# Slot management of the 4 KiB and 4.5 KiB SBUF work tiles, from hand-numbered single-buffer tags to two shared multi-buffer tags

A Trainium2 kernel in Tile, reviewed for correctness before it was run.

## The reference

~~~python
import jax, jax.numpy as jnp
from jax import lax
import numpy as np
D_MODEL = 1024
BATCH = 1
SEQ = 1024
DEPTH = 1
MIX_WIDTH = D_MODEL
POOL_WIDTH = MIX_WIDTH // 2
POOL_WINDOWS = (2, 4, 8, 16)
N_POOL_GROUPS = len(POOL_WINDOWS)
POOL_GROUP = POOL_WIDTH // N_POOL_GROUPS
NA_WIDTH = MIX_WIDTH - POOL_WIDTH
NA_HEAD_DIM = 64
NA_HEADS = NA_WIDTH // NA_HEAD_DIM
GRID_W = 64
WIN_ROWS = 8
WIN_COLS = 16
COL_BLOCK = 16
COL_BAND = 2 * WIN_COLS
N_COL_BLOCKS = GRID_W // COL_BLOCK
D_FF = 4 * D_MODEL
IN_WIDTH = POOL_WIDTH + 3 * NA_WIDTH
EPS = 1e-6
kernel_name = "hybrid_pool_neighbourhood_attn_block"
def rmsnorm(x, g):
    x32 = x.astype(jnp.float32)
    y = x32 * lax.rsqrt(jnp.mean(jnp.square(x32), axis=-1, keepdims=True) + EPS)
    return y.astype(x.dtype) * g
def pool_mixer(u, w_pool, pool_scale):
    B, T, _ = u.shape
    u32 = u.astype(jnp.float32)
    cs = jnp.concatenate([jnp.zeros((B, 1, POOL_WIDTH), jnp.float32),
                          jnp.cumsum(u32, axis=1)], axis=1)
    t = jnp.arange(T)
    outs = []
    for gi, w in enumerate(POOL_WINDOWS):
        sl = slice(gi * POOL_GROUP, (gi + 1) * POOL_GROUP)
        lo = jnp.clip(t - w // 2, 0, T)
        hi = jnp.clip(t - w // 2 + w, 0, T)
        cs_g = cs[:, :, sl]
        win_sum = jnp.take(cs_g, hi, axis=1) - jnp.take(cs_g, lo, axis=1)
        mean = win_sum / (hi - lo).astype(jnp.float32)[None, :, None]
        outs.append(mean - u32[:, :, sl])
    pooled = jnp.stack(outs, axis=2).astype(u.dtype)
    mixed = jnp.einsum('btgc,gcd->btgd', pooled, w_pool)
    return mixed.reshape(B, T, POOL_WIDTH) * pool_scale
def neighbourhood_attention(q, k, v, rpb):
    B, T, H, dh = q.shape
    rows = T // GRID_W
    kr = min(WIN_ROWS, rows)
    scale = dh ** -0.5
    def to_grid(a):
        return a.reshape(B, rows, GRID_W, H, dh).transpose(0, 3, 1, 2, 4)
    q_g, k_g, v_g = to_grid(q), to_grid(k), to_grid(v)
    cols = np.arange(GRID_W)
    c0 = np.clip(cols - WIN_COLS // 2, 0, GRID_W - WIN_COLS)
    band_start = np.clip(np.arange(N_COL_BLOCKS) * COL_BLOCK - WIN_COLS // 2, 0, GRID_W - COL_BAND)
    key_cols = band_start[:, None] + np.arange(COL_BAND)
    q_cols = (np.arange(N_COL_BLOCKS) * COL_BLOCK)[:, None] + np.arange(COL_BLOCK)
    qc0 = c0[q_cols][:, :, None]
    kc = key_cols[:, None, :]
    col_ok = (kc >= qc0) & (kc < qc0 + WIN_COLS)
    dc_idx = np.clip(kc - q_cols[:, :, None] + WIN_COLS - 1, 0, 2 * WIN_COLS - 2)
    bias_c = rpb[:, :, dc_idx]
    col_ok_b = jnp.asarray(col_ok)[:, :, None, :]
    def row_block(r):
        r0 = jnp.clip(r - kr // 2, 0, rows - kr)
        k_rows = lax.dynamic_slice_in_dim(k_g, r0, kr, axis=2)
        v_rows = lax.dynamic_slice_in_dim(v_g, r0, kr, axis=2)
        k_band = jnp.take(k_rows, key_cols, axis=3)
        v_band = jnp.take(v_rows, key_cols, axis=3)
        q_row = lax.dynamic_index_in_dim(q_g, r, axis=2, keepdims=False)
        q_row = q_row.reshape(B, H, N_COL_BLOCKS, COL_BLOCK, dh)
        s = jnp.einsum('bhjqd,bhijkd->bhjqik', q_row, k_band).astype(jnp.float32) * scale
        dr_idx = r0 + jnp.arange(kr) - r + (WIN_ROWS - 1)
        bias = jnp.take(bias_c, dr_idx, axis=1).transpose(0, 2, 3, 1, 4)
        s = s + bias[None].astype(jnp.float32)
        s = jnp.where(col_ok_b, s, -jnp.inf)
        p = jax.nn.softmax(s.reshape(B, H, N_COL_BLOCKS, COL_BLOCK, kr * COL_BAND), axis=-1)
        p = p.reshape(B, H, N_COL_BLOCKS, COL_BLOCK, kr, COL_BAND).astype(v.dtype)
        o = jnp.einsum('bhjqik,bhijkd->bhjqd', p, v_band)
        return o.reshape(B, H, GRID_W, dh)
    out = lax.map(row_block, jnp.arange(rows))
    return out.transpose(1, 0, 3, 2, 4).reshape(B, T, H * dh)
def setup_inputs(seed: int = 0) -> dict:
    key = jax.random.key(seed)
    ks = jax.random.split(key, 12)
    f32 = jnp.float32
    x = jax.random.normal(ks[0], (BATCH, SEQ, D_MODEL), f32)
    norm_mix_g = 1.0 + 0.02 * jax.random.normal(ks[1], (DEPTH, D_MODEL), f32)
    w_in = jax.random.normal(ks[2], (DEPTH, D_MODEL, IN_WIDTH), f32) * D_MODEL ** -0.5
    w_pool = jax.random.normal(ks[3], (DEPTH, N_POOL_GROUPS, POOL_GROUP, POOL_GROUP), f32) * POOL_GROUP ** -0.5
    pool_scale = 1.0 + 0.1 * jax.random.normal(ks[4], (DEPTH, POOL_WIDTH), f32)
    rpb = 0.5 * jax.random.normal(ks[5], (DEPTH, NA_HEADS, 2 * WIN_ROWS - 1, 2 * WIN_COLS - 1), f32)
    w_out = jax.random.normal(ks[6], (DEPTH, MIX_WIDTH, D_MODEL), f32) * MIX_WIDTH ** -0.5
    norm_mlp_g = 1.0 + 0.02 * jax.random.normal(ks[7], (DEPTH, D_MODEL), f32)
    w_up = jax.random.normal(ks[8], (DEPTH, D_MODEL, D_FF), f32) * D_MODEL ** -0.5
    w_down = jax.random.normal(ks[9], (DEPTH, D_FF, D_MODEL), f32) * D_FF ** -0.5
    final_g = 1.0 + 0.02 * jax.random.normal(ks[10], (D_MODEL,), f32)
    return {"x": x, "norm_mix_g": norm_mix_g, "w_in": w_in, "w_pool": w_pool,
            "pool_scale": pool_scale, "rpb": rpb, "w_out": w_out,
            "norm_mlp_g": norm_mlp_g, "w_up": w_up, "w_down": w_down,
            "final_g": final_g}
def reference(x, norm_mix_g, w_in, w_pool, pool_scale, rpb, w_out,
              norm_mlp_g, w_up, w_down, final_g):
    B, T, _ = x.shape
    for l in range(DEPTH):
        h = rmsnorm(x, norm_mix_g[l])
        proj = h @ w_in[l]
        u = proj[..., :POOL_WIDTH]
        q, k, v = jnp.split(proj[..., POOL_WIDTH:], 3, axis=-1)
        q = q.reshape(B, T, NA_HEADS, NA_HEAD_DIM)
        k = k.reshape(B, T, NA_HEADS, NA_HEAD_DIM)
        v = v.reshape(B, T, NA_HEADS, NA_HEAD_DIM)
        a = pool_mixer(u, w_pool[l], pool_scale[l])
        b = neighbourhood_attention(q, k, v, rpb[l])
        x = x + jnp.concatenate([a, b], axis=-1) @ w_out[l]
        h = rmsnorm(x, norm_mlp_g[l])
        x = x + jnp.square(jax.nn.relu(h @ w_up[l])) @ w_down[l]
    return rmsnorm(x, final_g)
_drawn_inputs = setup_inputs
def setup_inputs(seed=0):
    import zlib
    import numpy as np
    out = dict(_drawn_inputs(seed))
    spreads = {}
    factors = {'norm_mix_g': 4.407, 'norm_mlp_g': 3.445, 'final_g': 2.916}
    for name, (base, spread) in spreads.items():
        noise = np.random.default_rng([zlib.crc32(name.encode()), seed]).standard_normal(out[name].shape)
        drawn = base * np.exp(spread * noise) if base else spread * noise
        out[name] = __import__('jax').numpy.asarray(drawn.astype(out[name].dtype))
    for name, factor in factors.items():
        out[name] = (out[name] * factor).astype(out[name].dtype)
    return out
~~~

## The kernel before

This version deadlocked:

~~~text
DeadlockException: Deadlock detected!
Tile vhl_1232 (needed by I-1233, InstTensorCopy from kernel.py::96) is waiting for a slot of tag 'k4_9' of pool 'k4' (bufs=1); all of that tag's slots are held by bt_857.
Tile wraw_2027 (needed by I-2028, InstDMACopy from kernel.py::159) is waiting for a slot of tag 'k4_6' of pool 'k4' (bufs=1); all of that tag's slots are held by vhl_1576.
Tile pth_1530 (needed by I-1531, InstTensorCopy from kernel.py::96) is waiting for a slot of tag 'pth' (without tag= or offset=, a tile's tag is its name) of pool 'sp' (bufs=2); all of that tag's slots are held by pth_1456, pth_1494.
Tile wraw_2222 (needed by I-2223, InstDMACopy from kernel.py::159) is waiting for a slot of tag 'k4_0' of pool 'k4' (bufs=1); all of that tag's slots are held by vhl_1766.
Tile ps_T_1608 (needed by I-1609, InstMatmult from kernel.py::462) is waiting for a slot of tag 'T' of pool 'psum' (bufs=2); all of that tag's slots are held by ps_T_1526, ps_T_1564.
Tile s_1710 (needed by I-1712, InstCustomDveAnt from kernel.py::441) is waiting for a slot of tag 's' (without tag= or offset=, a tile's tag is its name) of pool 'sp' (bufs=4); all of that tag's slots are held by s_1523, s_1561, s_1605, s_1677.
Tile vhl_1930 (needed by I-1931, InstTensorCopy from kernel.py::96) is waiting for a slot of tag 'k4_5' of pool 'k4' (bufs=1); all of that tag's slots are held by mx_1549.
[cut]
~~~

Parts that the change does not touch are left out, as marked.

~~~python
from contextlib import ExitStack
import concourse.bass as bass
import concourse.tile as tile
from concourse import mybir
from concourse.masks import make_identity
from concourse._compat import with_exitstack
F32 = mybir.dt.float32
F32R = mybir.dt.float32r
AF = mybir.ActivationFunctionType
ALU = mybir.AluOpType
PSUM = bass.MemoryType.PSUM
DRAM = bass.MemoryType.DRAM
P = 128
T = 1024
D = 1024
DFF = 4096
NC8 = 8
HALF = 512
WINDOWS = (2, 4, 8, 16)
GW = 64
EPS = 1e-6
BIG = 1e30
BANDS = ((0, 24, 0), (8, 32, 1), (24, 32, 1), (40, 24, 2))
WIDTHS = (24, 32, 24)
WOFF = (0, 24, 56)
WSUM = 80
KR = 12
NPAIR = 16
NARROW, WIDE = 12, 4
PAD = 72
EARLY = 2
LOADS, CUTS, STAGGERED = 10, 4, 4
@with_exitstack
def block_kernel(ctx, tc, x, norm_mix_g, w_in, w_pool, pool_scale, rpb, w_out,
# ... lines 35 to 41 left out
    w_up = w_up[0]
    w_down = w_down[0]
    out = out[0]
    const = ctx.enter_context(tc.tile_pool(name="const", bufs=1))
    dram = ctx.enter_context(tc.tile_pool(name="dram", bufs=1, space=DRAM))
    psum = ctx.enter_context(tc.tile_pool(name="psum", bufs=2, space=PSUM))
    small = ctx.enter_context(tc.tile_pool(name="small", bufs=4))
    pad = ctx.enter_context(tc.tile_pool(name="pad", bufs=1))
    pad.tile([P, PAD], F32, name="padding")
    ka = ctx.enter_context(tc.tile_pool(name="ka", bufs=2, side="right", reuse_waits="tile"))
    k2 = ctx.enter_context(tc.tile_pool(name="k2", bufs=4, side="right"))
    first = ExitStack()
    kb = first.enter_context(tc.tile_pool(name="kb", bufs=2, side="right"))
    k4 = first.enter_context(tc.tile_pool(name="k4", bufs=1, side="right"))
    def bank(tag):
        return psum.tile([P, 512], F32, tag=tag, name=f"ps_{tag}")
    def t2(name, dt=F32):
        return k2.tile([P, 512], dt, tag="k2", name=name)
    turn4 = [0, 0, 0]
    slot_of, free4 = {}, []
    def at4(i, name, dt=F32, n=1024):
        t = k4.tile([P, n if i < NARROW else 1152], dt, tag=f"k4_{i}", name=name)
        t = t if i < NARROW else t[:, :n]
        slot_of[id(t)] = i, t
        return t
    def t4(name, dt=F32):
        i = turn4[0] % NARROW
        turn4[0] += 1
        return at4(i, name, dt)
    def t4w(name, k=1):
        i = NARROW + 2 * (k - 1) + turn4[k] % 2
        turn4[k] += 1
        return at4(i, name, n=1040)
    def take4(name, dt=F32):
        return at4(free4.pop(0), name, dt)
    def give4(*ts):
        for t in ts:
            free4.append(slot_of[id(t)][0])
    def t16(pool, name):
        return pool.tile([P, 4096], F32R, tag="k16", name=name)
    def r32(ap):
        return ap.bitcast(F32)
    ident = const.tile([P, P], F32, name="ident")
    make_identity(nc, ident)
    mhalf = const.tile([P, 1], F32, name="mhalf")
    nc.gpsimd.memset(mhalf, -0.5)
    psc = const.tile([P, 4], F32, name="psc")
    ef = const.tile([P, 4, 16], F32, name="ef")
    for g, w in enumerate(WINDOWS):
        for t in range(w // 2):
            nc.gpsimd.memset(ef[:, g, t:t + 1], w / (t + w // 2))
        for i in range(w // 2 - 1):
            nc.gpsimd.memset(ef[:, g, 8 + i:9 + i], w / (w - 1 - i))
    def split(hi, lo, src, lo_eng=None):
        nc.scalar.copy(out=hi, in_=src)
        (lo_eng or nc.vector).tensor_tensor(out=lo, in0=src, in1=r32(hi), op=ALU.subtract)
    def rstd(ssq):
        ms = small.tile([P, 1], F32, tag="ms", name="ms")
        if len(ssq) == 2:
            nc.gpsimd.tensor_scalar(out=ms, in0=ssq[0], scalar1=ssq[1], scalar2=EPS,
                                    op0=ALU.add, op1=ALU.add)
        else:
            nc.gpsimd.tensor_scalar(out=ms, in0=ssq[0], scalar1=EPS, scalar2=None, op0=ALU.add)
        rs = small.tile([P, 1], F32, tag="rs", name="rs")
        nc.gpsimd.tensor_tensor(out=rs, in0=ms, in1=mhalf, op=ALU.pow)
        return rs
    def sumsq(src, scratch):
        ssq = small.tile([P, 1], F32, tag="ssq", name="ssq")
        nc.scalar.activation(out=scratch, in_=src, func=AF.Square, scale=D ** -0.5, accum_out=ssq)
        return ssq
    def normed(src, gs, hn):
        n = D // len(gs)
        cuts = [slice(k * n, (k + 1) * n) for k in range(len(gs))]
        rs = rstd([sumsq(src[:, c], hn[:, c]) for c in cuts])
        for c, g in zip(cuts, gs):
            nc.vector.scalar_tensor_tensor(out=hn[:, c], in0=src[:, c], scalar=rs, in1=g,
                                           op0=ALU.mult, op1=ALU.mult)
    def transposed(hn, hi, lo, t0, tags):
        for g in range(2):
            pt = bank(tags[g])
            for k in range(4):
                c = 4 * g + k
                nc.tensor.transpose(pt[:, k * P:(k + 1) * P], hn[:, c * P:(c + 1) * P], ident)
            split(hi[g][:, :, t0:t0 + P], lo[g][:, :, t0:t0 + P],
                  pt.rearrange("p (k t) -> p k t", k=4))
# ... lines 127 to 134 left out
    def step(k):
        if later and k % 4 == 0:
            later.pop(0)()
    def flush():
        while later:
            later.pop(0)()
    def run(steps):
        for k, _ in enumerate(steps):
            step(k)
    def quads(ts):
        return [t.rearrange("p (c t) -> p c t", c=4) for t in ts]
    vd = dram.tile([T, HALF], F32, name="vd")
    ad = dram.tile([T, D], F32, name="ad")
    di = dram.tile([8, 5, 16, KR, WSUM], F32, name="di")
    df = dram.tile([8, 8, 16, 8, WSUM], F32, name="df")
    x2 = dram.tile([T, D], F32, name="x2")
    us = [dram.tile([NPAIR, P, HALF], F32, name=f"us{i}") for i in range(7)]
    def pieces(hi, lo, src, n, eng=None):
        w = src.shape[1] // n
        for k in range(n):
            sl = slice(k * w, (k + 1) * w)
            later.append(lambda sl=sl: split(hi[:, sl], lo[:, sl], src[:, sl], lo_eng=eng))
    def fetch(col):
        raw = t4("wraw").rearrange("p (c n) -> p c n", c=NC8)
        nc.sync.dma_start(out=raw, in_=w_in[:, col:col + P].rearrange("(c p) n -> p c n", p=P))
        wh = t4("wh", F32R).rearrange("p (c n) -> p c n", c=NC8)
        wl = t4("wl", F32R).rearrange("p (c n) -> p c n", c=NC8)
        return wh, wl, raw
    hh, hl = zip(*[quads([t16(k, "hh"), t16(k, "hl")]) for k in (ka, kb)])
    with ExitStack() as pv:
        vp = pv.enter_context(tc.tile_pool(name="vp", bufs=1))
        hp_ = pv.enter_context(tc.tile_pool(name="hn", bufs=2))
        wvh = vp.tile([P, NC8, HALF], F32R, name="wvh")
        wvl = vp.tile([P, NC8, HALF], F32R, name="wvl")
        gb = vp.tile([P, D], F32, name="gb")
        ones = vp.tile([1, P], F32, name="ones")
        grow = vp.tile([1, D], F32, name="grow")
        xts, raws = [], []
        def load_x(tt, parts=1):
            xt = t4("xt")
            n = D // parts
            for k in range(parts):
                nc.sync.dma_start(out=xt[:, k * n:(k + 1) * n],
                                  in_=x[tt * P:(tt + 1) * P, k * n:(k + 1) * n])
            xts.append(xt)
        tb = pv.enter_context(tc.tile_pool(name="tb", bufs=1))
        p0 = tb.tile([8, 15, 72], F32, name="p0")
        strip = tb.tile([P, 15, 32], F32, name="strip")
        nc.gpsimd.memset(ones, 1.0)
        nc.vector.memset(p0, 0.0)
        nc.scalar.dma_start(out=grow, in_=norm_mix_g)
        load_x(0, 2)
        for i in range(4):
            raw = at4(NARROW + i, "wvraw").rearrange("p (c n) -> p c n", c=2)
            nc.sync.dma_start(out=raw, in_=w_in[2 * i * P:2 * (i + 1) * P, 1536:2048]
                              .rearrange("(c p) n -> p c n", p=P))
            raws.append(raw)
            if i == 1:
                load_x(1)
        nc.sync.dma_start(out=p0[:, :, 32:63], in_=rpb)
        with nc.allow_non_contiguous_dma(reason="512 scales"):
            nc.sync.dma_start(out=psc, in_=pool_scale.rearrange("o (g p) -> p (o g)", p=P))
        for tt in range(2, NC8):
            load_x(tt)
        gps = [bank("O") for _ in range(2)]
        for nh, ps in enumerate(gps):
            nc.tensor.matmul(ps, ones, grow[:, nh * HALF:(nh + 1) * HALF], start=True, stop=True)
        def norm_x(tt):
            hn = hp_.tile([P, D], F32, tag="hn", name="hn")
            normed(xts[tt], gps if tt == 0 else [gb], hn)
            return hn
        def project_v(tt):
            tsl = slice(tt * P, (tt + 1) * P)
            ps = bank("pp")
            for c in range(NC8):
                g, k = divmod(c, 4)
                run(three(ps, hh[g][:, k, tsl], hl[g][:, k, tsl], wvh[:, c, :], wvl[:, c, :],
                          c == 0, c == NC8 - 1))
            vs = t2("vs")
            nc.scalar.copy(out=vs, in_=ps)
# ... lines 215 to 219 left out
        for b in range(16):
            nc.sync.dma_start(out=strip[8 * b:8 * b + 8], in_=p0[:, :, 39 - b:71 - b])
        for c in range(NC8):
            split(wvh[:, c, :], wvl[:, c, :], raws[c // 2][:, c % 2, :])
        tf = tb.tile([P, 15, WSUM], F32, name="tf")
        ti = tb.tile([P, 16, WSUM], F32, name="ti")
        def build_tables():
            nc.vector.memset(ti, BIG)
            for jt in range(3):
                w, o = WIDTHS[jt], WOFF[jt]
                so = 8 if jt == 0 else 0
                nc.vector.tensor_copy(out=tf[:, :, o:o + w], in_=strip[:, :, so:so + w])
                def keep(lo, hi, cm, cs, base):
# ... lines 233 to 239 left out
                elif jt == 1:
                    keep(0, 32, -1, 8, 7)
                    keep(0, 32, 1, -8, 120)
                else:
                    keep(0, 8, -1, 8, 7)
                    keep(0, 24, 1, -8, 120)
# ... lines 246 to 255 left out
        for o in order:
            if isinstance(o, str):
                cols += [512 + int(o[1]) * P, 1024 + int(o[1]) * P]
            else:
                cols.append(o * P)
        weights = [fetch(cols.pop(0))]
        def loaded():
            flush()
            w = weights.pop(0)
            if weights:
                pieces(*weights[0], 2, nc.gpsimd)
            if cols:
                weights.append(fetch(cols.pop(0)))
            return w
        hn = norm_x(1)
        for tt in range(NC8):
            if tt + 1 < NC8:
                transposed(hn, hh, hl, (tt + 1) * P, ("S", "T"))
            if tt + 2 < NC8:
                hn = norm_x(tt + 2)
            project_v(tt)
            if tt == 3:
                build_tables()
            if tt == 3:
                weights.append(fetch(cols.pop(0)))
            if tt == 5:
                pieces(*weights[0], 2, nc.gpsimd)
                flush()
            if tt == 5:
                store_tables()
    def project(w, pss, chunks=range(NC8), blocked=False):
        for th, ps in pss:
            sl = slice(th * HALF, (th + 1) * HALF)
            for c in chunks:
                g, k = divmod(c, 4)
                ah, al = hh[g][:, k, sl], hl[g][:, k, sl]
                if blocked:
                    ah = ah.rearrange("p (r j c) -> p j r c", r=8, j=4)
                    al = al.rearrange("p (r j c) -> p j r c", r=8, j=4)
                yield from three(ps, w[0][:, c, :], w[1][:, c, :], ah, al, c == 0, c == NC8 - 1)
    mixed = {}
    def pool_group(g, loaded):
        w = WINDOWS[g]
        wgt = loaded()
        u = t4w("u")
        nc.gpsimd.memset(u[:, 0:8], 0.0)
        nc.gpsimd.memset(u[:, 1032:1040], 0.0)
        for th in range(2):
            ps = bank("pp")
            yield from project(wgt, [(th, ps)])
            nc.scalar.copy(out=u[:, 8 + th * HALF:8 + (th + 1) * HALF], in_=ps)
        wg = k2.tile([P, 512], F32, tag="k2", name="wr")[:, :P]
        nc.sync.dma_start(out=wg, in_=w_pool[g])
        wgs = k2.tile([P, 512], F32R, tag="k2", name="wgs")
        plh, pll = [], []
        sums = [u, t4w("ps0", 2)]
        def first():
            nc.vector.tensor_tensor(out=sums[1][:, 1:1040], in0=u[:, 0:1039], in1=u[:, 1:1040], op=ALU.add)
        def double(k, lo, hi):
            s, d = sums[-1], t4w("ps1", 2)
            nc.vector.tensor_tensor(out=d[:, lo:hi], in0=s[:, lo - k:hi - k], in1=s[:, lo + k:hi + k], op=ALU.add)
            sums.append(d)
        def mean():
            s = sums[-1]
            nl, nr = w // 2, w // 2 - 1
            nc.vector.tensor_tensor(out=s[:, 8:8 + nl], in0=s[:, 8:8 + nl], in1=ef[:, g, 0:nl], op=ALU.mult)
            if nr:
                nc.vector.tensor_tensor(out=s[:, 1032 - nr:1032], in0=s[:, 1032 - nr:1032],
                                        in1=ef[:, g, 8:8 + nr], op=ALU.mult)
            nc.vector.scalar_tensor_tensor(out=u[:, 8:1032], in0=s[:, 8:1032], scalar=1.0 / w,
                                           in1=u[:, 8:1032], op0=ALU.mult, op1=ALU.subtract)
        def weights_split():
            split(wgs[:, :P], wgs[:, P:2 * P], wg)
        def parts(k):
            if k == 0:
                plh.append(t4("plh", F32R))
                pll.append(t4("pll", F32R))
            sl = slice(k * HALF, (k + 1) * HALF)
            split(plh[0][:, sl], pll[0][:, sl], u[:, 8 + k * HALF:8 + (k + 1) * HALF])
        chain = [first]
        k, lo, hi = 1, 1, 1040
        while 2 * k < w:
            lo, hi = lo + k, hi - k
            chain.append(lambda k=k, lo=lo, hi=hi: double(k, lo, hi))
            k *= 2
        later.extend(chain + [mean, weights_split, lambda: parts(0), lambda: parts(1)])
        def last():
            mixed[g] = t4("mx")
            for th in range(2):
                sl = slice(th * HALF, (th + 1) * HALF)
# ... lines 346 to 349 left out
    with ExitStack() as pt_:
        bp = pt_.enter_context(tc.tile_pool(name="bp", bufs=1))
        qk = pt_.enter_context(tc.tile_pool(name="qk", bufs=12))
        sp = pt_.enter_context(tc.tile_pool(name="sp", bufs=4))
        bias = {}
        for e in range(2):
            for rb in range(2):
                bt = bp.tile([P, KR, WSUM], F32, name=f"bias{e}{rb}")
                nc.gpsimd.memset(bt, BIG)
                bias[e, rb] = bt
        def load_bias(h, e, rb):
            bt = bias[e, rb]
            if rb == 0:
                nc.sync.dma_start(out=bt[64:128], in_=di[h, 0:4].rearrange("s b r c -> (s b) r c"))
                nc.sync.dma_start(out=bt[0:64, 0:8, :], in_=df[h, 0:4].rearrange("s b r c -> (s b) r c"))
            else:
                nc.sync.dma_start(out=bt[0:80], in_=di[h].rearrange("s b r c -> (s b) r c"))
                nc.sync.dma_start(out=bt[80:128, 4:12, :], in_=df[h, 5:8].rearrange("s b r c -> (s b) r c"))
        def load_v(hp, j):
            c0, w, _ = BANDS[j]
            raw = t2("vraw").rearrange("p (c n) -> p c n", c=4)
            for c in range(4):
                src = bass.AP(vd.tensor, vd.offset + (c * 4 * GW + c0) * HALF + hp * P,
                              [[GW * HALF, 4], [HALF, w], [1, P]])
                nc.sync.dma_start(out=raw[:4 * w, c, :], in_=src)
            return raw
        def split_v(raw, j):
            w = BANDS[j][1]
            vhl = t4("vhl", F32R).rearrange("p (c s d) -> p c s d", c=4, s=4)
            split(vhl[:4 * w, :, 0:4:3, :], vhl[:4 * w, :, 1:3, :],
                  raw[:4 * w].rearrange("p c (e d) -> p c e d", e=2), lo_eng=nc.gpsimd)
            return vhl
        def tq(name):
            return qk.tile([P, T], F32R, tag="qk", name=name)
# ... lines 384 to 386 left out
        def project_qk(hp, loaded, last_first=False):
# ... lines 388 to 413 left out
            if last_first:
                pss = [(th, bank("pp")) for th in range(2)]
                yield from project(wgt, pss, range(4))
                yield from project(wgt, pss, range(4, NC8))
                for th, ps in pss:
                    evac(th, ps)
            else:
                for th in range(2):
                    ps = bank("pp")
                    yield from project(wgt, [(th, ps)])
                    evac(th, ps)
        tiles = [(hp, j, e, rb) for hp in range(4) for j in range(4) for e in range(2) for rb in range(2)]
        bs, vraw, vhls, state = [], {}, {}, {}
        def scores(i):
            hp, j, e, rb = tiles[i]
# ... lines 429 to 438 left out
            s = sp.tile([P, 384], F32, tag="s", name="s")
            mn = small.tile([P, 1], F32, tag="mn", name="mn")
# ... lines 441 to 448 left out
        def softmax(i, s, mn):
            n = KR * BANDS[tiles[i][1]][1]
            sm = small.tile([P, 1], F32, tag="sm", name="sm")
            nc.scalar.activation(out=s[:, :n], in_=s[:, :n], func=AF.Exp,
                                 bias=mn, scale=-1.0, accum_out=sm)
            ri = small.tile([P, 1], F32, tag="ri", name="ri")
# ... lines 455 to 457 left out
        def turned(i, s):
# ... lines 459 to 462 left out
            pth = sp.tile([P, 3, 2, P], F32R, tag="pth", name="pth", bufs=2)
# ... lines 464 to 477 left out
        def gathered(i, po):
# ... lines 479 to 483 left out
            o1 = sp.tile([P, 2, P], F32, tag="o1", name="o1", bufs=2)
            nc.scalar.copy(out=o1[me], in_=pov[ot, :, 0, :])
            nc.vector.tensor_tensor(out=o1[me], in0=pov[me, :, 0, :], in1=o1[me], op=ALU.add)
            bv = bs[hp].rearrange("p (r c) -> p r c", c=GW)[me, :, 16 * j:16 * j + 16]
            nc.vector.tensor_tensor(
                out=bv, in0=pov[me, :, 1, :].rearrange("p r (a b) -> p r a b", b=16),
                in1=o1[me].rearrange("p r (a b) -> p (r a) b", b=16), op=ALU.add)
        def wo_half(i):
            wos[i] = t16(ka, "woh"), t16(ka, "wol")
            for c in range(4):
                wo_chunk(i, c)
        def wo_chunk(i, c):
            raw = t4("woraw")
            nc.sync.dma_start(out=raw, in_=w_out[i * HALF + c * P:i * HALF + (c + 1) * P, :])
            cs = slice(c * D, (c + 1) * D)
            pieces(wos[i][0][:, cs], wos[i][1][:, cs], raw, 2, nc.gpsimd if c % 2 else None)
        def out_half(ms, wo, tt, nh, ps):
            tl = slice((tt % 4) * P, (tt % 4 + 1) * P)
            for c in range(4):
                sl = slice(c * D + nh * HALF, c * D + (nh + 1) * HALF)
                yield from three(ps, ms[c][:, 0, tl], ms[c][:, 1, tl], wo[0][:, sl], wo[1][:, sl],
                                 c == 0, c == 3)
        def m_split(src, th, t):
            m = t.rearrange("p (l t) -> p l t", l=2)
            split(m[:, 0, :], m[:, 1, :], src[:, th * HALF:(th + 1) * HALF])
            return m
        mts = []
        def m_attn(h, th, t):
            mts.append(t)
            mb[th].append(m_split(bs[h], th, t))
        wos = {}
        ma, mb = [[], []], [[], []]
        def out_pools():
            wos[1] = t16(kb, "woh"), t16(kb, "wol")
            for th in range(2):
                for tt in range(4 * th, 4 * th + 4):
                    if tt % 2 == 0:
                        wo_chunk(1, tt // 2)
                    xt = t4("xt")
                    nc.sync.dma_start(out=xt, in_=x[tt * P:(tt + 1) * P, :])
                    for nh in range(2):
                        nsl = slice(nh * HALF, (nh + 1) * HALF)
                        ps = bank("pp")
                        yield from out_half(ma[th], wos[0], tt, nh, ps)
                        nc.vector.tensor_tensor(out=xt[:, nsl], in0=ps, in1=xt[:, nsl], op=ALU.add)
                    nc.sync.dma_start(out=ad[tt * P:(tt + 1) * P, :], in_=xt)
                    if th == 0:
                        later.append(lambda g=tt: ma[1].append(m_split(mixed[g], 1, tq("msp"))))
                    elif tt < 7:
                        later.append(lambda h=tt - 4: m_attn(h, 0, t4("msp", F32R)))
                if th == 0:
                    flush()
        def filler():
            finish = None
            for o in order[1:]:
                if isinstance(o, str):
                    steps = project_qk(int(o[1]), loaded, o == "q3")
                else:
                    steps = pool_group(o, loaded)
                if finish:
# ... lines 544 to 549 left out
                if o == "q3":
                    later.extend(lambda g=g: ma[0].append(m_split(mixed[g], 0, t4("msp", F32R))) for g in range(4))
                    for _ in range(32):
                        next(steps)
# ... lines 554 to 575 left out
        soft, turn = {}, {}
        for i in range(len(tiles) + 3):
            if i < len(tiles):
                hp, j, e, rb = tiles[i]
                if (j, e, rb) == (0, 0, 0):
                    bs.append(t4("bt"))
                soft[i], mn = scores(i)
            if i - 2 in soft:
                turn[i - 2] = turned(i - 2, soft.pop(i - 2))
            if i < len(tiles):
                softmax(i, soft[i], mn)
                if i % 4 == 1:
                    v = i // 4 + 1
                    if v < 16:
                        vhls[divmod(v, 4)] = split_v(vraw[divmod(v, 4)], v % 4)
                    if v + 1 < 16:
                        vraw[divmod(v + 1, 4)] = load_v(*divmod(v + 1, 4))
            at = 11 * i if i < 46 else 506 + (i - 46) * 8.4
            pump(at + 5)
            po = values(i - 3, turn.pop(i - 3)) if i - 3 in turn else None
            pump(at + 11)
            if po is not None:
                gathered(i - 3, po)
        for _, k in fill:
            step(0)
        flush()
        m_attn(3, 0, t4("msp", F32R))
    hb = ctx.enter_context(tc.tile_pool(name="hb", bufs=5, reuse_waits="tile"))
    def t_op(pool):
        return pool.tile([P, 2, 4, HALF], F32R, tag="h" if pool is hb else "k16", name="hop")
    ops = {i: t_op(hb) for i in (1, 5, 2, 3, 4)}
    ops.update({i: t_op(ka) for i in (6, 7)})
    live = {slot_of[id(t)][0] for t in mts + bs}
    free4.extend(i for i in [(turn4[0] + k) % NARROW for k in range(NARROW)] + [*range(NARROW, NARROW + WIDE)]
                 if i not in live)
    def load_early(b):
        t = take4("uraw")
        raw = t.rearrange("p (c n) -> p c n", c=NC8)
        nc.sync.dma_start(out=raw, in_=w_up[:, 2 * b * P:(2 * b + 1) * P]
                          .rearrange("(c p) n -> p c n", p=P))
        return t, raw
    def split_early(t, raw):
        out = []
        for k in range(2):
            s = take4("us", F32R).rearrange("p (l c n) -> p l c n", l=2, c=4)
            split(s[:, 0], s[:, 1], raw[:, 4 * k:4 * k + 4, :])
            out.append(s)
        give4(t)
        return out
    def product(ps, s, t, more=False):
        for c in range(4):
            run(three(ps, s[:, 0, c], s[:, 1, c], t[:, 0, c], t[:, 1, c], c == 0 and not more, c == 3, more))
    def op_split(i, tsl, src):
        split(ops[i][:, 0, :, tsl], ops[i][:, 1, :, tsl], src)
    halves = {}
    def h2t(hn, tt, parts=(0, 1)):
        th, t0 = divmod(tt, 4)
        tsl = slice(t0 * P, (t0 + 1) * P)
        if 0 in parts:
            pts = []
            for g in range(2):
                pt = bank("ST"[g])
                for k in range(4):
                    c = 4 * g + k
                    nc.tensor.transpose(pt[:, k * P:(k + 1) * P], hn[:, c * P:(c + 1) * P], ident)
                pts.append(pt.rearrange("p (k t) -> p k t", k=4))
            if th == 0:
                halves[t0] = []
                for i, pv in zip((1, 2), pts):
                    b = t2("b").rearrange("p (k t) -> p k t", k=4)
                    nc.scalar.copy(out=b, in_=pv)
                    op_split(i, tsl, b)
                    halves[t0].append(b)
                return
            tt1, tt2 = [t2("t").rearrange("p (k t) -> p k t", k=4) for _ in range(2)]
            nc.vector.tensor_tensor(out=tt1, in0=pts[0], in1=halves[t0][0], op=ALU.subtract)
            op_split(5, tsl, tt1)
            nc.vector.tensor_tensor(out=tt2, in0=pts[1], in1=tt1, op=ALU.subtract)
            op_split(6, tsl, tt2)
            halves[t0] += [tt2, pts[1]]
        if 1 in parts and th == 1:
            b11, b21, tt2, b22 = halves.pop(t0)
            nc.vector.tensor_tensor(out=b11, in0=tt2, in1=b11, op=ALU.subtract)
            op_split(7, tsl, b11)
            op_split(3, tsl, b22)
            nc.vector.tensor_tensor(out=b21, in0=tt2, in1=b21, op=ALU.subtract)
            op_split(4, tsl, b21)
    gb2 = take4("gb2")
    nc.sync.dma_start(out=gb2, in_=norm_mlp_g[0].partition_broadcast(P))
    acc = {}
    before = None
    raw_early, early = [], []
    tiles_o = [0, 4, 1, 5, 2, 3, 6, 7]
    def load_acc(k):
        if k < NC8:
            tt = tiles_o[k]
            a = acc[tt] = take4("acc")
            nc.sync.dma_start(out=a, in_=ad[tt * P:(tt + 1) * P, :])
    load_acc(0)
    load_acc(1)
    for n, tt in enumerate(tiles_o):
        a = acc[tt]
        for nh in range(2):
            nsl = slice(nh * HALF, (nh + 1) * HALF)
            ps = bank(("pp", "O")[n % 2])
            run(out_half(mb[tt // 4], wos[1], tt, nh, ps))
            nc.vector.tensor_tensor(out=a[:, nsl], in0=ps, in1=a[:, nsl], op=ALU.add)
        nc.sync.dma_start(out=x2[tt * P:(tt + 1) * P, :], in_=a)
        if before:
            h2t(*before)
            give4(before[0])
        hn = take4("hn2")
        normed(a, [gb2], hn)
        give4(a)
        before = hn, tt
        if n == 0:
            for h in range(4):
                m_attn(h, 1, take4("msp", F32R))
            give4(*bs)
        load_acc(n + 2)
        if tt == 3:
            give4(*mts[:4])
        if n >= NC8 - EARLY - 1 and len(raw_early) < EARLY:
            raw_early.append(load_early(len(raw_early)))
        if n >= NC8 - EARLY:
            early.append(split_early(*raw_early[len(early)]))
    ctx.enter_context(tc.manual_schedule())
    px, pe, pw, pz = {}, {}, {}, {}
    for b in range(EARLY):
        px[b], pe[b] = bank("pp"), bank("O")
        product(px[b], early[b][0], ops[1])
        product(pe[b], early[b][1], ops[2])
        if b == 0:
            h2t(*before, (0,))
    first.close()
    u2 = ctx.enter_context(tc.tile_pool(name="u2", bufs=16, side="right", reuse_waits="tile"))
    wr = ctx.enter_context(tc.tile_pool(name="wr", bufs=3, side="right", reuse_waits="tile"))
    sp_ = ctx.enter_context(tc.tile_pool(name="sp_", bufs=10, side="right", reuse_waits="tile"))
    raws, temps = {}, {}
    def load_up(b):
        raws[b] = wr.tile([P, NC8, 2 * P], F32, tag="raw", name="wraw")
        nc.sync.dma_start(out=raws[b], in_=w_up[:, 2 * b * P:2 * (b + 1) * P]
                          .rearrange("(c p) n -> p c n", p=P))
    for b in range(3):
        load_up(b)
    cuts = {}
    def cut(b, i):
        raw = raws[b]
        a11, a12 = raw[:, 0:4, 0:P], raw[:, 4:8, 0:P]
        a21, a22 = raw[:, 0:4, P:2 * P], raw[:, 4:8, P:2 * P]
        src = {1: a11, 2: a12, 3: a12, 4: a22, 7: a21}.get(i)
        if i == 5:
            src = temps[b] = sp_.tile([P, 4, P], F32, tag="t", name="t", bufs=2)
# ... lines 729 to 734 left out
        elif i == 3:
            nc.vector.tensor_tensor(out=src, in0=src, in1=temps.pop(b), op=ALU.subtract)
        s = sp_.tile([P, 2, 4, P], F32R, tag="s", name="s")
        split(s[:, 0], s[:, 1], src)
# ... lines 739 to 743 left out
    def tu(name):
        return u2.tile([P, HALF], F32, tag="u", name=name)
# ... lines 746 to 751 left out
    cut(1, 6)
    h2t(*before, (1,))
    def copied(ps, name):
        c = tu(name)
        nc.scalar.copy(out=c, in_=ps)
        return c
    def stored(i, b, src):
        nc.sync.dma_start(out=us[i - 1][b], in_=src)
    def relu2(ps, other, sub=False):
        r = tu("r")
        if sub:
            nc.vector.tensor_tensor(out=r, in0=other, in1=ps, op=ALU.subtract)
        else:
            nc.vector.tensor_tensor(out=r, in0=ps, in1=other, op=ALU.add)
        nc.scalar.activation(out=r, in_=r, func=AF.Relu)
# ... lines 767 to 769 left out
    def u_sums(b):
        sums = {}
        def one(i, x, y, op):
            def go():
                z = r12[b] if i == 7 else tu("s")
                sums[i] = z
                nc.vector.tensor_tensor(out=z, in0=x(), in1=y(), op=op)
                stored(i, b, z)
            lazy.append(go)
        one(5, lambda: r12[b], lambda: r22[b], ALU.add)
        one(6, lambda: sums[5], lambda: r11[b], ALU.subtract)
        one(7, lambda: r11[b], lambda: r12[b], ALU.subtract)
        one(3, lambda: r21[b], lambda: sums[6], ALU.subtract)
    def multiply(b, i):
        s = cuts.pop((b, i))
        if i == 1:
            px[b] = bank("pp")
# ... lines 787 to 797 left out
        elif i == 3:
            product(pw[b], s, ops[3], True)
        else:
            pz[b] = bank("T")
            product(pz[b], s, ops[4])
    def evacuate(b, i):
# ... lines 804 to 816 left out
        elif i == 3:
            r12[b] = relu2(pw[b], m16[b])
        else:
            r21[b] = relu2(pz[b], m167[b], sub=True)
            stored(2, b, r21[b])
            u_sums(b)
    wd = w_down.rearrange("(b k p) (j n) -> k j p b n", k=2, p=P, j=2)
    def quarter(*homes):
        ts = [None, None]
        def part(b, n=1):
            k = b // 8
            if ts[k] is None:
                pool = homes[k]
                ts[k] = pool.tile([P, 8, HALF], F32, tag="h" if pool is hb else "k16", name="pq")
            return ts[k][:, b % 8:b % 8 + n, :]
        return part
    def kept(name):
# ... lines 834 to 846 left out
    def load_d(i, b):
        if b % 2:
            return
        if b % 4 == 0:
            loaded_u[i, b // 4] = wr.tile([P, 4, HALF], F32, tag="raw", name="ur")
        u = loaded_u[i, b // 4][:, b % 4:b % 4 + 2]
        if plan[i][0]:
            k, j, dst = plan[i][0]
            nc.sync.dma_start(out=dst(b, 2), in_=wd[k, j][:, b:b + 2, :])
        nc.sync.dma_start(out=u, in_=us[i - 1][b:b + 2].rearrange("b p n -> p b n"))
    def cut_pair(i, b):
        _, right, total = plan[i]
# ... lines 859 to 863 left out
        for src in (u[:, b % 4:b % 4 + 1, :], right(b)):
            t = sp_.tile([P, 2, HALF], F32R, tag="s", name="st")
            split(t[:, 0:1], t[:, 1:2], src)
            out.append(t)
        cut_d[i, b] = out
    seq = [(0, 5), (0, 6), (1, 5), (1, 6), (0, 7), (0, 3), (0, 4), (1, 7), (1, 3), (1, 4)]
    seq += [(b, i) for b in range(EARLY, NPAIR) for i in (1, 5, 6, 2, 7, 3, 4)]
    done = set(cuts)
    queue = [x for x in seq if x not in done]
    loads, splits = order_d[:LOADS], order_d[:CUTS]
    for n, x in enumerate(seq):
        while queue and seq.index(queue[0]) <= n + 5:
            cut(*queue.pop(0))
        multiply(*x)
        if n >= 1:
# ... lines 879 to 882 left out
        if lazy and x[1] != 7:
            lazy.pop(0)()
        left = len(seq) - 1 - n
        if left <= 5:
            for _ in range(2):
                if loads:
                    load_d(*loads.pop(0))
        if left <= 2:
            cut_pair(*splits.pop(0))
    evacuate(*seq[-1])
    while lazy:
        lazy.pop(0)()
    def four(s, t, tt, ps, first, last, more):
        tl = slice(tt * P, (tt + 1) * P)
        run(three(ps[tt], s[:, 0, tl], s[:, 1, tl], t[:, 0], t[:, 1], first and not more, last, more))
    def residual(c, th, j):
        for tt in range(4):
# ... lines 900 to 911 left out
    TAGS = ("pp", "O", "S", "T")
# ... lines 913 to 923 left out
    def prepared(tt):
        scr = t2("scr")
        q = const.tile([P, 1], F32, name=f"q{tt}")
        nc.scalar.activation(out=scr, in_=c[5][tt], func=AF.Square, scale=D ** -0.5, accum_out=q)
        ssq22.append(q)
        nc.vector.tensor_tensor(out=c[5][tt], in0=c[5][tt], in1=gf[0][:, HALF:], op=ALU.mult)
    def after(i, b):
# ... lines 931 to 944 left out
        elif b == 2:
# ... lines 946 to 949 left out
            elif i == 3:
                residual(c[16], 0, 1)
                misc = hb.tile([P, 4, D], F32, tag="h", name="misc")
                gf.append(misc[:, 0])
                ys.extend([misc[:, 1], misc[:, 2]])
                nc.sync.dma_start(out=gf[0], in_=final_g.partition_broadcast(P))
            elif i == 2:
# ... lines 957 to 996 left out
_INS = ['x', 'norm_mix_g', 'w_in', 'w_pool', 'pool_scale', 'rpb', 'w_out',
        'norm_mlp_g', 'w_up', 'w_down', 'final_g']
_OUTS = [((1, 1024, 1024), 'float32')]
def kernel(**inputs):
# ... lines 1001 to 1007 left out
    for name in _INS:
        a = _np.ascontiguousarray(inputs[name])
        arrays[f"in_{name}_dram"] = a
        args.append(nc.dram_tensor(f"in_{name}_dram", a.shape, _mybir.dt.from_np(a.dtype), kind="ExternalInput").ap())
    for i, (shape, dtype) in enumerate(_OUTS):
        dt = _mybir.dt.from_np(_np.dtype(dtype))
        args.append(nc.dram_tensor(f"out_{i}_dram", shape, dt, kind="ExternalOutput").ap())
# ... lines 1015 to 1019 left out
~~~

## The change

The kernel used to give every work tile of pool `k4` a fixed slot, most of them by a round-robin counter, with a hand-kept free list for the output-projection phase. The change replaces this with one tag `k4` of `NARROW` = 12 buffers and one tag `k4w` of `WIDE` = 4 buffers, so that a new tile takes whichever slot is free. Long-lived tiles such as `bt` and `mx` then no longer stand in the way of a short-lived tile with the same number. The helpers `at4`, `take4`, `give4` and the bookkeeping in `mts` and `live` go away.

~~~diff
--- before.py
+++ after.py
@@ -56,28 +56,12 @@
     def bank(tag):
         return psum.tile([P, 512], F32, tag=tag, name=f"ps_{tag}")
     def t2(name, dt=F32):
         return k2.tile([P, 512], dt, tag="k2", name=name)
-    turn4 = [0, 0, 0]
-    slot_of, free4 = {}, []
-    def at4(i, name, dt=F32, n=1024):
-        t = k4.tile([P, n if i < NARROW else 1152], dt, tag=f"k4_{i}", name=name)
-        t = t if i < NARROW else t[:, :n]
-        slot_of[id(t)] = i, t
-        return t
     def t4(name, dt=F32):
-        i = turn4[0] % NARROW
-        turn4[0] += 1
-        return at4(i, name, dt)
-    def t4w(name, k=1):
-        i = NARROW + 2 * (k - 1) + turn4[k] % 2
-        turn4[k] += 1
-        return at4(i, name, n=1040)
-    def take4(name, dt=F32):
-        return at4(free4.pop(0), name, dt)
-    def give4(*ts):
-        for t in ts:
-            free4.append(slot_of[id(t)][0])
+        return k4.tile([P, 1024], dt, tag="k4", name=name, bufs=NARROW)
+    def t4w(name, n=1040):
+        return k4.tile([P, 1152], F32, tag="k4w", name=name, bufs=WIDE)[:, :n]
     def t16(pool, name):
         return pool.tile([P, 4096], F32R, tag="k16", name=name)
     def r32(ap):
         return ap.bitcast(F32)
@@ -184,9 +168,9 @@
         nc.vector.memset(p0, 0.0)
         nc.scalar.dma_start(out=grow, in_=norm_mix_g)
         load_x(0, 2)
         for i in range(4):
-            raw = at4(NARROW + i, "wvraw").rearrange("p (c n) -> p c n", c=2)
+            raw = t4w("wvraw", 1024).rearrange("p (c n) -> p c n", c=2)
             nc.sync.dma_start(out=raw, in_=w_in[2 * i * P:2 * (i + 1) * P, 1536:2048]
                               .rearrange("(c p) n -> p c n", p=P))
             raws.append(raw)
             if i == 1:
@@ -307,13 +291,13 @@
         wg = k2.tile([P, 512], F32, tag="k2", name="wr")[:, :P]
         nc.sync.dma_start(out=wg, in_=w_pool[g])
         wgs = k2.tile([P, 512], F32R, tag="k2", name="wgs")
         plh, pll = [], []
-        sums = [u, t4w("ps0", 2)]
+        sums = [u, t4w("ps0")]
         def first():
             nc.vector.tensor_tensor(out=sums[1][:, 1:1040], in0=u[:, 0:1039], in1=u[:, 1:1040], op=ALU.add)
         def double(k, lo, hi):
-            s, d = sums[-1], t4w("ps1", 2)
+            s, d = sums[-1], t4w("ps1")
             nc.vector.tensor_tensor(out=d[:, lo:hi], in0=s[:, lo - k:hi - k], in1=s[:, lo + k:hi + k], op=ALU.add)
             sums.append(d)
         def mean():
             s = sums[-1]
@@ -506,11 +490,9 @@
         def m_split(src, th, t):
             m = t.rearrange("p (l t) -> p l t", l=2)
             split(m[:, 0, :], m[:, 1, :], src[:, th * HALF:(th + 1) * HALF])
             return m
-        mts = []
         def m_attn(h, th, t):
-            mts.append(t)
             mb[th].append(m_split(bs[h], th, t))
         wos = {}
         ma, mb = [[], []], [[], []]
         def out_pools():
@@ -604,24 +586,19 @@
     def t_op(pool):
         return pool.tile([P, 2, 4, HALF], F32R, tag="h" if pool is hb else "k16", name="hop")
     ops = {i: t_op(hb) for i in (1, 5, 2, 3, 4)}
     ops.update({i: t_op(ka) for i in (6, 7)})
-    live = {slot_of[id(t)][0] for t in mts + bs}
-    free4.extend(i for i in [(turn4[0] + k) % NARROW for k in range(NARROW)] + [*range(NARROW, NARROW + WIDE)]
-                 if i not in live)
     def load_early(b):
-        t = take4("uraw")
-        raw = t.rearrange("p (c n) -> p c n", c=NC8)
+        raw = t4("uraw").rearrange("p (c n) -> p c n", c=NC8)
         nc.sync.dma_start(out=raw, in_=w_up[:, 2 * b * P:(2 * b + 1) * P]
                           .rearrange("(c p) n -> p c n", p=P))
-        return t, raw
-    def split_early(t, raw):
+        return raw
+    def split_early(raw):
         out = []
         for k in range(2):
-            s = take4("us", F32R).rearrange("p (l c n) -> p l c n", l=2, c=4)
+            s = t4("us", F32R).rearrange("p (l c n) -> p l c n", l=2, c=4)
             split(s[:, 0], s[:, 1], raw[:, 4 * k:4 * k + 4, :])
             out.append(s)
-        give4(t)
         return out
     def product(ps, s, t, more=False):
         for c in range(4):
             run(three(ps, s[:, 0, c], s[:, 1, c], t[:, 0, c], t[:, 1, c], c == 0 and not more, c == 3, more))
@@ -659,18 +636,18 @@
             op_split(7, tsl, b11)
             op_split(3, tsl, b22)
             nc.vector.tensor_tensor(out=b21, in0=tt2, in1=b21, op=ALU.subtract)
             op_split(4, tsl, b21)
-    gb2 = take4("gb2")
+    gb2 = t4("gb2")
     nc.sync.dma_start(out=gb2, in_=norm_mlp_g[0].partition_broadcast(P))
     acc = {}
     before = None
     raw_early, early = [], []
     tiles_o = [0, 4, 1, 5, 2, 3, 6, 7]
     def load_acc(k):
         if k < NC8:
             tt = tiles_o[k]
-            a = acc[tt] = take4("acc")
+            a = acc[tt] = t4("acc")
             nc.sync.dma_start(out=a, in_=ad[tt * P:(tt + 1) * P, :])
     load_acc(0)
     load_acc(1)
     for n, tt in enumerate(tiles_o):
@@ -682,24 +659,19 @@
             nc.vector.tensor_tensor(out=a[:, nsl], in0=ps, in1=a[:, nsl], op=ALU.add)
         nc.sync.dma_start(out=x2[tt * P:(tt + 1) * P, :], in_=a)
         if before:
             h2t(*before)
-            give4(before[0])
-        hn = take4("hn2")
+        hn = t4("hn2")
         normed(a, [gb2], hn)
-        give4(a)
         before = hn, tt
         if n == 0:
             for h in range(4):
-                m_attn(h, 1, take4("msp", F32R))
-            give4(*bs)
+                m_attn(h, 1, t4("msp", F32R))
         load_acc(n + 2)
-        if tt == 3:
-            give4(*mts[:4])
         if n >= NC8 - EARLY - 1 and len(raw_early) < EARLY:
             raw_early.append(load_early(len(raw_early)))
         if n >= NC8 - EARLY:
-            early.append(split_early(*raw_early[len(early)]))
+            early.append(split_early(raw_early[len(early)]))
     ctx.enter_context(tc.manual_schedule())
     px, pe, pw, pz = {}, {}, {}, {}
     for b in range(EARLY):
         px[b], pe[b] = bank("pp"), bank("O")
~~~

## The check

The check is the build for the chip, then a run in the instruction-level simulator with its race detector on. The run must end, and the outputs must be finite and agree with the reference within bounds. The ways it can end:

A. it passes
B. a data race: two accesses to the same memory (SBUF, PSUM or DRAM) that nothing orders, a PSUM bank conflict among them
C. a semaphore race: a wait that different increments can meet, or an increment or clear that is not ordered with a wait and can change what the wait sees
D. deadlock or hang: instructions wait on each other for ever, whether the build finds the cycle, the simulator stops, or the run times out
E. NaN or inf turns up in an output or on the way
F. wrong values: finite, but they differ from the reference by more than the check allows
G. a read of memory that was never written or still holds another tile's data, or an access out of bounds
H. the build refuses the kernel: no space, an operand or instruction that the hardware rules do not allow, or a check of the builder such as low-precision accumulation
I. the chip stops the program with an error

## The review, before the run

The arithmetic, dtypes and access patterns are unchanged, so the risk is slots. A tile gets its slot at its first write, and tiles of one tag are served in program order. A tag is therefore stuck only if every holder's last access depends on the tile that waits or on something else that is stalled.

**`k4`, attention phase (12 slots).** Weights take up to six slots: current `wh`/`wl`, next raw/`wh`/`wl`, and one raw beyond. `vhl` takes two or three, `bt` grows to four and `mx` to four, and `plh`/`pll` take two.
- Around the last pool groups, strict program order would ask for more than 12.
- Reordering resolves this. The pool projection already holds its weights, and its banks drain into `u`, a `k4w` tile. Both `wh`/`wl` and `plh`/`pll` can then be released without the waiting tile.
- Near `q3`, three `bt`, four `mx`, four `msp` and one `vhl` make 12. The four `mx` are released by `m_split(mixed[g], 1, tq("msp"))`, which needs a `qk` slot and no `k4` slot. This looks feasible, but part of the filler is not shown.

**`k4w` (4 slots).** The four `wvraw` are gone before the pools. A pool group holds `u`, the last sum and the new sum, which is three. Safe.

**`k4`, output phase.** The wide slots are no longer available here.
- At n = 0: four `bt`, four first-half `msp`, `gb2`, two `acc` and one `hn2` make 12.
- `acc` 0 is released after `normed`. Each `m_attn(h, 1, ...)` takes one slot and releases one `bt`.
- Afterwards: eight `msp`, `gb2`, one `hn2` and two `acc` again make 12. `h2t(*before)` releases the old `hn2` before the new one.
- After tt = 3 the first four `msp` are released, so `uraw` and `us` fit. Tight, but it closes.

**`k2` (`bufs=4`), same phase.** The change does not touch this pool, but the phase must get through it. `h2t` runs one trip behind `tiles_o = [0, 4, 1, 5, 2, 3, 6, 7]`.
- A first-half tile makes two `t2("b")` and keeps them in `halves[t0]`.
- A second-half tile makes two `t2("t")` and releases the pair only after `halves.pop(t0)`.
- h2t(0): 2 held. h2t(4): 4, then 0. h2t(1): 2. h2t(5): 4, then 0.
- h2t(2): 2 held. h2t(3): 4 held, namely `halves[2]` and `halves[3]`.
- h2t(6), called at n = 7: `tt1, tt2 = [t2("t")...]` asks for a fifth and a sixth slot.

The write of `tt1` reads `halves[2][0]`. That tile and `halves[2][1]` are last used in part 1 of the same call, which needs `tt2`, which needs `tt1`. The two tiles of `halves[3]` wait for h2t(7), whose own `t` tiles come behind `tt1` in the same tag. No holder can be released first, and reordering cannot help. The interleaved order 0, 4, 1, 5, 2, 6, 3, 7 would peak at exactly four, but this order puts 3 before 6. No line shown gives `k2` more slots or redefines `t2`.

**Races and PSUM.** The scheduler orders tile accesses. `pp`, `O`, `S` and `T` with two buffers each make eight banks. `h2t` takes one `S` and one `T` per call and introduces no new overlap.

**Space.** 12 × 4096 + 4 × 4608 bytes is the old total, so pool sizes do not grow.

**Pool close.** `before[0]` and the `us` tiles are last read before `first.close()`; `h2t(*before, (1,))` does not touch `hn`. Safe.

**Uninitialised reads and numerics.** The `[:, :n]` slices keep the old widths, and the values are unchanged.

Least trusted place: `k2` in `h2t` at the sixth tile, four slots against a demand for five and then six.

A 0.07, B 0.02, C 0.01, D 0.85, E 0.01, F 0.01, G 0.01, H 0.02, I 0.00

Forecast: D.

## The result

The version deadlocked.

~~~text
DeadlockException: Deadlock detected!
Tile t_4112 (needed by I-4114, InstTensorTensor from kernel.py::628) is waiting for a slot of tag 'k2' of pool 'k2' (bufs=4); all of that tag's slots are held by b_3990, b_3994, b_4049, b_4053.
Tile wraw_4285 (needed by I-4286, InstDMACopy from kernel.py::689) is waiting for a slot of tag 'raw' of pool 'wr' (bufs=3); all of that tag's slots are held by wraw_4225, wraw_4227, wraw_4229.
If the tiles on a line above must be live at the same time, raise bufs= for their tag or give some of them another tag.
  line 987, in kernel: with _tile.TileContext(nc, schedule_with_timeline_sim=True) as tc:
~~~

## The repair

A later version passed the same check. Against the failing version:

~~~diff
--- before.py
+++ after.py
@@ -20,19 +20,19 @@
 GW = 64
 EPS = 1e-6
 BIG = 1e30
 BANDS = ((0, 24, 0), (8, 32, 1), (24, 32, 1), (40, 24, 2))
 WIDTHS = (24, 32, 24)
 WOFF = (0, 24, 56)
 WSUM = 80
 KR = 12
 NPAIR = 16
-NARROW, WIDE = 12, 4
+NARROW, WIDE = 13, 3
 PAD = 72
 EARLY = 2
 LOADS, CUTS, STAGGERED = 10, 4, 4
 @with_exitstack
 def block_kernel(ctx, tc, x, norm_mix_g, w_in, w_pool, pool_scale, rpb, w_out,
                  norm_mlp_g, w_up, w_down, final_g, out):
     nc = tc.nc
     x = x[0]
     w_in = w_in[0]
@@ -163,19 +163,19 @@
             xts.append(xt)
         tb = pv.enter_context(tc.tile_pool(name="tb", bufs=1))
         p0 = tb.tile([8, 15, 72], F32, name="p0")
         strip = tb.tile([P, 15, 32], F32, name="strip")
         nc.gpsimd.memset(ones, 1.0)
         nc.vector.memset(p0, 0.0)
         nc.scalar.dma_start(out=grow, in_=norm_mix_g)
         load_x(0, 2)
         for i in range(4):
-            raw = t4w("wvraw", 1024).rearrange("p (c n) -> p c n", c=2)
+            raw = (t4w("wvraw", 1024) if i < WIDE else t4("wvraw")).rearrange("p (c n) -> p c n", c=2)
             nc.sync.dma_start(out=raw, in_=w_in[2 * i * P:2 * (i + 1) * P, 1536:2048]
                               .rearrange("(c p) n -> p c n", p=P))
             raws.append(raw)
             if i == 1:
                 load_x(1)
         nc.sync.dma_start(out=p0[:, :, 32:63], in_=rpb)
         with nc.allow_non_contiguous_dma(reason="512 scales"):
             nc.sync.dma_start(out=psc, in_=pool_scale.rearrange("o (g p) -> p (o g)", p=P))
         for tt in range(2, NC8):
@@ -612,20 +612,22 @@
             pts = []
             for g in range(2):
                 pt = bank("ST"[g])
                 for k in range(4):
                     c = 4 * g + k
                     nc.tensor.transpose(pt[:, k * P:(k + 1) * P], hn[:, c * P:(c + 1) * P], ident)
                 pts.append(pt.rearrange("p (k t) -> p k t", k=4))
             if th == 0:
                 halves[t0] = []
-                for i, pv in zip((1, 2), pts):
-                    b = t2("b").rearrange("p (k t) -> p k t", k=4)
+                both = t4("both") if t0 == 2 else None
+                for g, (i, pv) in enumerate(zip((1, 2), pts)):
+                    b = t2("b") if both is None else both[:, g * HALF:(g + 1) * HALF]
+                    b = b.rearrange("p (k t) -> p k t", k=4)
                     nc.scalar.copy(out=b, in_=pv)
                     op_split(i, tsl, b)
                     halves[t0].append(b)
                 return
             tt1, tt2 = [t2("t").rearrange("p (k t) -> p k t", k=4) for _ in range(2)]
             nc.vector.tensor_tensor(out=tt1, in0=pts[0], in1=halves[t0][0], op=ALU.subtract)
             op_split(5, tsl, tt1)
             nc.vector.tensor_tensor(out=tt2, in0=pts[1], in1=tt1, op=ALU.subtract)
             op_split(6, tsl, tt2)
~~~

## Which parts matter

Each of these was run through the same check:

- only the part of the repair at lines 29 to 29 (from `NARROW, WIDE = 12, 4`) of the failing version: deadlocked, as before
- only the part of the repair at lines 172 to 172 (from `raw = t4w("wvraw", 1024).rearrange("p (c n) -> p c n", c=2)`) of the failing version: deadlocked, as before
- only the part of the repair at lines 621 to 622 (from `for i, pv in zip((1, 2), pts):`) of the failing version: passed the check

## Why

The fault is in pool `k2`, whose one tag has `bufs=4`. The function `h2t` needs more than four of its tiles at once under the order `tiles_o = [0, 4, 1, 5, 2, 3, 6, 7]`.

`h2t(*before)` runs one trip behind the loop. A first-half tile (`th == 0`) makes two tiles with `t2("b")` and keeps them in `halves[t0]`. A second-half tile makes `tt1, tt2` with `t2("t")`. It lets the old pair go only in part 1, after `halves.pop(t0)`.

The tiles held in `k2`, in code order:
- Trip n = 1, h2t(0): two held.
- Trip n = 2, h2t(4): four, then none.
- Trip n = 3, h2t(1): two.
- Trip n = 4, h2t(5): four, then none.
- Trip n = 5, h2t(2): two.
- Trip n = 6, h2t(3): four, namely `halves[2]` and `halves[3]`.
- Trip n = 7, h2t(6): `tt1` is the fifth and `tt2` the sixth.

The holders come first in code and the waiter after them. The release of `halves[2]` is later still, in part 1 of h2t(6). It needs `tt2`, which is computed from `tt1`. `halves[3]` is released only by h2t(7), whose own `t` tiles come behind `tt1` in the same tag. Reordering cannot break this.

The message agrees. Line 628, counted from the repair's hunk header, is the `tensor_tensor` that writes `tt1`. The four holders are all named `b`.

The second line of the message is downstream. Line 689 is the DMA in `load_up`. The three holders fit the loop `for b in range(3): load_up(b)`, and the waiter is a later load. Those raws are released by cuts. In code the cuts come after `h2t(*before, (0,))`, which is h2t(7), and `tc.manual_schedule()` keeps them behind it on their engines, while the `t` tiles of h2t(7) come behind `tt1` in `k2`. Part of that chain is left out, but the partial runs settle that this line is no separate fault: the `h2t` part alone passed.

The deciding part of the repair is at lines 621 to 622. For `t0 == 2` the two `b` halves now lie in one `t4("both")` tile of `k4`. Then h2t(3) leaves two in `k2`, h2t(6) peaks at four and falls back to two, and part 0 of h2t(7) reaches four again. This is a cure, because the demand now fits the slots.

The parts at line 29 (`NARROW, WIDE`) and line 172 (`wvraw`) each deadlocked alone, and neither is needed. `k4` holds `both` with 12 slots: by h2t(2) the four first-half `msp` tiles of `mb[0]` have had their last read, in `out_half` for tile 3 of the same trip. By count the peak while `both` is live is 12, in trip n = 6. The two parts move one wide slot to a narrow one and give `k4` one spare slot by this count, at the cost of one in `k4w`.

The change from the previous version did not write this fault: `k2`, `t2`, the use of `t2` in `h2t` and `tiles_o` are untouched. The earlier message is cut, so it is not settled whether `k2` was already listed there or was hidden behind the `k4` stalls. The new message no longer names `k4`. Other remedies, such as `bufs=6` for `k2` or the order 0, 4, 1, 5, 2, 6, 3, 7, were not run.

## On a chip

This fault does no harm on a chip, because the build stops in `TileContext` with the `DeadlockException` and yields no program to load. This rests on the tool message; nothing shown tells what a program forced past it would do.

## The review in hindsight

The review was right, and it named both the pool and the call. The deciding step was to count `k2` over the whole trip list, although the change does not touch that pool. From "h2t(3): 4 held, namely `halves[2]` and `halves[3]`" it went on to the two tiles that h2t(6) asks for. It then showed that the release of each holder lies behind `tt1`.

One wording is loose. The summary says "`k2` in `h2t` at the sixth tile". The sixth call, h2t(3), fills the four slots; the call that blocks is the seventh, for tile index 6. The body of the review has this right.

The review did not foresee the second line of the message, the stall of `raw` in `wr`. That line follows from the first and did not bear on the forecast. Its remark that the interleaved order "would peak at exactly four" is a count that was not run.

## What to carry to other kernels

When a change frees one pool of a deadlock, count every other pool that the later phases use, the untouched ones included; here the build went on to stop in a pool that the change never mentions. Where tiles are kept in a dictionary across loop trips, walk the actual trip order and write down the live count per trip, because two neighbouring producers can double the demand. When a message has several lines, look for the stall that comes first in code order: here the `h2t` part alone passed, and the later `raw` stall needed no repair of its own.
